# A change to a kernel

A Trainium2 kernel in raw Bass. Each change is traced through the code before it is run; then its result is given, and at the end why.

## The inputs

From the reference program:

~~~python
D_MODEL = 1024
BATCH = 1
SEQ = 1024
DEPTH = 1
FOX_HEADS = 8
FOX_HEAD_DIM = 64
FOX_WIDTH = FOX_HEADS * FOX_HEAD_DIM
Q_BLOCK = 128
RWKV_HEADS = 8
RWKV_HEAD_DIM = 64
RWKV_WIDTH = RWKV_HEADS * RWKV_HEAD_DIM
DECAY_LORA = 64
AAA_LORA = 64
GATE_LORA = 128
LN_X_EPS = 64e-5
N_BRANCHES = 2
SHIFT_WIDTH = 3 * RWKV_WIDTH + DECAY_LORA + AAA_LORA + GATE_LORA
IN_SPLITS = [FOX_WIDTH, 2 * FOX_WIDTH, 3 * FOX_WIDTH, 3 * FOX_WIDTH + FOX_HEADS,
             3 * FOX_WIDTH + FOX_HEADS + SHIFT_WIDTH]
D_IN = 3 * FOX_WIDTH + FOX_HEADS + SHIFT_WIDTH + N_BRANCHES * D_MODEL
RWKV_SPLITS = [RWKV_WIDTH, 2 * RWKV_WIDTH, 3 * RWKV_WIDTH, 3 * RWKV_WIDTH + DECAY_LORA,
               3 * RWKV_WIDTH + DECAY_LORA + AAA_LORA]
N_GROUPS = 4
EXPERTS_PER_GROUP = 8
N_EXPERTS = N_GROUPS * EXPERTS_PER_GROUP
TOP_K = 2
D_EXPERT = 512
MOE_BLOCK = 128
NORM_EPS = 1e-6
kernel_name = 'fox_rwkv7_hmoe_adaln_block'
~~~

The reference program's inputs, by name, type and shape:

~~~text
x: float32 [1, 1024, 1024]
c: float32 [1, 1024]
ada_w: float32 [1, 1024, 6144]
ada_b: float32 [1, 6144]
norm1_g: float32 [1, 1024]
w_in: float32 [1, 1024, 5384]
fox_forget_b: float32 [1, 8]
shift_mu: float32 [1, 1792]
rwkv_w0: float32 [1, 512]
rwkv_w2: float32 [1, 64, 512]
rwkv_a0: float32 [1, 512]
rwkv_a2: float32 [1, 64, 512]
rwkv_g2: float32 [1, 128, 512]
rwkv_k_k: float32 [1, 512]
rwkv_k_a: float32 [1, 512]
rwkv_r_k: float32 [1, 8, 64]
ln_x_g: float32 [1, 512]
ln_x_b: float32 [1, 512]
w_out_fox: float32 [1, 512, 1024]
w_out_rwkv: float32 [1, 512, 1024]
w_o: float32 [1, 1024, 1024]
norm2_g: float32 [1, 1024]
router_group_w: float32 [1, 1024, 4]
router_group_b: float32 [1, 4]
router_expert_w: float32 [1, 1024, 32]
router_expert_b: float32 [1, 32]
exp_w1: float32 [1, 32, 1024, 512]
exp_w3: float32 [1, 32, 1024, 512]
exp_w2: float32 [1, 32, 512, 1024]
final_g: float32 [1024]
~~~

## The kernel

This version passes the check below. Parts that the changes do not touch are left out, as marked.

~~~python
from contextlib import ExitStack
import numpy as np
import concourse.bass as bass
from concourse import mybir
F32 = mybir.dt.float32
F32R = mybir.dt.float32r
I32 = mybir.dt.int32
ALU = mybir.AluOpType
ACT = mybir.ActivationFunctionType
AX = mybir.AxisListType
P = 128
D = 1024
S = 1024
TT = S // P
# ... lines 15 to 18 left out
NC5 = 512
# ... lines 20 to 37 left out
PERIOD = 6
STATIC = 3
BIGS = E // 2 + 1
INNER = (E - STATIC) // PERIOD
INNER_MAX = INNER + 5
# ... lines 43 to 49 left out
class Signals:
# ... lines 51 to 60 left out
    def next_stage(self, stage):
# ... lines 62 to 64 left out
        with self.nc.Block(f"{stage}_cleared") as block:
            @block.gpsimd
            def _(pool):
# ... lines 68 to 72 left out
        self.sig, self.ring = sig, ring
# ... lines 74 to 115 left out
        last = nc.tensor.matmul(out, a_lo, b_hi, start=False, stop=(i == n - 1))
    return last
def front(nc, sig, bank, const, keep, ins, dram, weights):
    h_hi, h_lo, c_silu, mod_bc, ring, w_f = (keep[n] for n in ("h_hi", "h_lo", "c_silu", "mod_bc", "ring", "w_f"))
# ... lines 120 to 125 left out
    with ExitStack() as ctx:
        sb = lambda name, shape, dt=F32: ctx.enter_context(nc.sbuf_tensor(name, shape, dt))
        def over(*specs):
            with ExitStack() as place:
                return [place.enter_context(nc.sbuf_tensor(name, shape, dt)) for name, shape, dt in specs]
# ... lines 131 to 146 left out
        c_col, gb_col, cols, ss, gb_rows = (small[:, int(i):int(j)] for i, j in zip(ends, ends[1:]))
# ... lines 148 to 175 left out
        def _(sp):
# ... lines 177 to 199 left out
        def _(pool):
# ... lines 201 to 207 left out
            pool.dma_start(mod_bc[:, 4, :], ins["norm2_g"].partition_broadcast(P).rearrange("p a n -> p (a n)")).then_inc(sig("g2_in"), 16)
# ... lines 209 to 216 left out
            for m in range(RWKV_TILES + 1):
                if m < RWKV_TILES:
                    i, cols, n = rwkv_part(m)
# ... lines 220 to 223 left out
                    pool.dma_start(shifted[:, m % 2, 0:n], dram["p_rwkv"][i * P:(i + 1) * P, cols]).then_inc(sig(f"prev_in{m % 2}"), 16)
                if m >= 1:
                    i, cols, n = rwkv_part(m - 1)
                    pool.wait_ge(sig("shift_sum"), m)
                    pool.dma_start(dram["p_mix"][i * P:(i + 1) * P, cols], shifted[:, (m - 1) % 2, 0:n]).then_inc(sig(f"mix_out{(m - 1) % 2}"), 16)
# ... lines 229 to 231 left out
        def _(dve):
            link = Link(dve, sig("dve_link_p"))
            tt, stt, ts = nc.vector.tensor_tensor, nc.vector.scalar_tensor_tensor, nc.vector.tensor_scalar
# ... lines 235 to 239 left out
            def shift(m):
                i, cols, n = rwkv_part(m)
# ... lines 242 to 247 left out
                tt(new, new, mu_bc[:, cols], ALU.mult).then_inc(sig("shift_scaled"), 1)
# ... lines 249 to 258 left out
            def mean_square(t):
                dve.wait_ge(sig("x_ss"), t + 1)
                ts(ss[:, t:t + 1], ss[:, t:t + 1], 1.0 / D, EPS, ALU.mult, ALU.add).then_inc(sig("x_ms"), 1)
# ... lines 262 to 264 left out
            def low(n):
                k, half = n % KT, n // KT
                dve.wait_ge(sig("h_hi"), n + 1)
                if by_dve(n):
                    ts(full[:, 2 * (n // 2 % 2), :], flip_bank(n), cols[:, KT + k:KT + k + 1], cols[:, k:k + 1], ALU.mult, ALU.add).then_inc(sig("h_full0"), 1)
# ... lines 270 to 299 left out
            tt(cols, bank[0][:, 0:2 * KT], gb_col[:, 0:2 * KT], ALU.add).then_inc(sig("cols_biased"), 1)
            dve.wait_ge(sig("cols_biased"), 1)
            tt(cols, bank[0][:, 2 * KT:4 * KT], cols, ALU.add).then_inc(sig("cols_sum"), 1)
            dve.wait_ge(sig("cols_sum"), 1)
            stt(out=cols[:, KT:2 * KT], in0=cols[:, KT:2 * KT], scalar=1.0, in1=gb_col[:, 2 * KT:3 * KT], op0=ALU.add, op1=ALU.mult).then_inc(sig("cols_ready"), 1)
# ... lines 305 to 334 left out
            for j in range(len(proj)):
                kind, num, _ = proj[j]
# ... lines 337 to 364 left out
        def _(act):
            def high(j):
# ... lines 367 to 371 left out
                nc.scalar.activation(w_of(w_hi, j)[:, :, 0:n], ring[:, i % 2, :, 0:n], ACT.Copy).then_inc(sig("w_hi"), 1)
            def square(t):
# ... lines 374 to 376 left out
                nc.scalar.activation(sq[:], x_in[:, t, :], ACT.Square, accum_out=ss[:, t:t + 1]).then_inc(sig("x_ss"), 1)
            def features(n):
                k, half = n % KT, n // KT
                act.wait_ge(sig("x_flipped"), n + 1)
                nc.scalar.activation(h_hi[:, k, half * NC5:(half + 1) * NC5], flip_bank(n), ACT.Identity,
                                     scale=cols[:, KT + k:KT + k + 1], bias=cols[:, k:k + 1]).then_inc(sig("h_hi"), 1)
                if not by_dve(n):
                    if n >= 4:
                        act.wait_ge(sig("h_lo"), n - 3)
                    nc.scalar.activation(full[:, 2 * (n // 2 % 2) + 1, :], flip_bank(n), ACT.Identity,
                                         scale=cols[:, KT + k:KT + k + 1], bias=cols[:, k:k + 1]).then_inc(sig("h_full1"), 1)
# ... lines 388 to 394 left out
            nc.scalar.activation(wf_r[:, 0], w_f[:], ACT.Copy).then_inc(sig("wf_hi"), 1)
# ... lines 396 to 398 left out
            for piece in range(KT // 2):
                ks = slice(2 * piece, 2 * piece + 2)
                nc.scalar.activation(w_hi[0][:, ks, :], ring[:, weights.turn["q", 0] % 2, ks, :], ACT.Copy).then_inc(sig("w0_hi"), 1)
# ... lines 402 to 405 left out
            def forget(half):
# ... lines 407 to 413 left out
                nc.scalar.activation(f_abs, f_abs, ACT.Exp, scale=-1.0).then_inc(sig("f_exp"), 1)
                act.wait_ge(sig("f_exp"), half + 1)
                nc.scalar.activation(f_abs, f_abs, ACT.Ln, bias=1.0).then_inc(sig("f_ln"), 1)
                if half:
                    act.wait_ge(sig("ncum"), 2)
                    nc.scalar.activation(f_work[0:H].bitcast(F32R), ncum[:], ACT.Copy).then_inc(sig("ncum_hi"), 1)
# ... lines 420 to 424 left out
            for j, (kind, num, src) in enumerate(proj):
                n = src.shape[2]
                if j == SUM_BEFORE:
                    for i in range(8):
                        act.wait_ge(sig("bc_full"), i + 1)
                        nc.scalar.activation(mod_dst(4 + i), bc_bank(i), ACT.Copy).then_inc(sig("bc_evac"), 1)
                for i in range(8):
# ... lines 432 to 434 left out
                    if kind in ("q", "k"):
# ... lines 436 to 439 left out
                        nc.scalar.activation(stage_r[:, fill % 3, 0, :], ps, ACT.Copy, scale=HD ** -0.5 if kind == "q" else 1.0).then_inc(sig("proj_evac"), 1)
# ... lines 441 to 444 left out
                    else:
# ... lines 446 to 453 left out
                        nc.scalar.activation(stage[:, b, 0:n], ps[:, 0:n], ACT.Sigmoid if kind == "gate" else ACT.Copy).then_inc(sig("proj_evac"), 1)
# ... lines 455 to 470 left out
        def _(pe):
# ... lines 472 to 495 left out
                    last = nc.tensor.transpose(flip_bank(n)[:, t * P:(t + 1) * P], x_in[:, half * HALF + t, k * P:(k + 1) * P], const["ident"][:])
# ... lines 497 to 519 left out
            nc.tensor.transpose(bank[7][:, 0:3 * KT], gb_rows, const["ident"][0:3 * KT, 0:3 * KT]).then_inc(sig("gb_flipped"), 1)
# ... lines 521 to 566 left out
def attend(nc, sig, bank, const, keep, ins, dram, ready, qk_even):
    psum = const["psum"]
# ... lines 569 to 573 left out
    with ExitStack() as ctx:
# ... lines 575 to 601 left out
        def _(sp):
# ... lines 603 to 630 left out
        def _(pool):
# ... lines 632 to 638 left out
        def _(pe):
# ... lines 640 to 670 left out
                        last = nc.tensor.transpose(bank[4 + part][:, i * P:(i + 1) * P], probs[:, e, n % 2, k * P:(k + 1) * P], const["ident"][:])
# ... lines 672 to 699 left out
        def _(act):
            def exponent(e):
                def piece(n):
# ... lines 703 to 707 left out
                    nc.scalar.activation(probs[:, e, n % 2, 0:width(n)], scores(e)[:, 0:width(n)], ACT.Exp,
                                         bias=neg_max[:, e, n:n + 1], accum_out=row_sum[:, e, n:n + 1]).then_inc(sig(f"probs{e}"), 1)
                return piece
            def evacuate(e, part):
                def piece(n):
# ... lines 713 to 718 left out
                    nc.scalar.activation(probs_t[:, e, n % 2, lo:lo + m], bank[4 + part][:, 0:m], ACT.Copy).then_inc(sig(f"probs_t{e}{part}"), 1)
                return piece
            act.wait_ge(sig("att_const"), 2)
            nc.scalar.activation(causal_r[:], causal[:], ACT.Copy).then_inc(sig("mask_r"), 1)
            nc.scalar.activation(ident_r[:], const["ident"][:], ACT.Copy).then_inc(sig("mask_r"), 1)
# ... lines 724 to 730 left out
        def _(dve):
# ... lines 732 to 795 left out
        b.update(w_route=sb("w_route", [P, KT, G + E]), b_route=sb("b_route", [P, G + E]), logits_t=sb("logits_t", [G + E, S]), ms=sb("ow_ms", [P, TT]))
# ... lines 797 to 851 left out
def recur(nc, sig, bank, const, keep, ins, ready, raw, dram, tm_fm, w_out_hi, w_out_lo, late):
    ident, psum = const["ident"], const["psum"]
    PAIRS = H // 2
    with ExitStack() as ctx:
# ... lines 856 to 906 left out
        def slot(h):
# ... lines 908 to 927 left out
        def _(sp):
# ... lines 929 to 1033 left out
        def _(pool):
# ... lines 1035 to 1073 left out
        def _(act):
            def copy(out, ps, name):
                nc.scalar.activation(out, ps, ACT.Copy).then_inc(sig(name), 1)
            def lora_in(t):
# ... lines 1078 to 1083 left out
                nc.scalar.activation(lora[:, P:2 * P], c[:, P:2 * P], ACT.Tanh, scale=0.5).then_inc(sig("lora"), 1)
# ... lines 1085 to 1089 left out
            def decay_tanh(t):
                act.wait_ge(sig("z_biased"), t + 1)
                nc.scalar.activation(sw[:], sw[:], ACT.Tanh, scale=0.5).then_inc(sig("z_tanh"), 1)
            def rate_tanh(t):
                act.wait_ge(sig("a_biased"), t + 1)
                nc.scalar.activation(aa[:], aa[:], ACT.Tanh, scale=0.5).then_inc(sig("a_tanh"), 1)
            def decay_in(t):
# ... lines 1097 to 1099 left out
                nc.scalar.activation(p_in[:], bank[4], ACT.Exp, scale=-EXPM05).then_inc(sig("p_in"), 1)
            def decay_inverse(t):
# ... lines 1102 to 1104 left out
                nc.scalar.activation(p_inv[:], bank[4], ACT.Exp, scale=EXPM05).then_inc(sig("p_inv"), 1)
            def decay_before(t):
# ... lines 1107 to 1109 left out
                nc.scalar.activation(p_ex[:], bank[5], ACT.Exp, scale=-EXPM05).then_inc(sig("p_ex"), 1)
            def chunk_decay(t):
# ... lines 1112 to 1114 left out
                nc.scalar.activation(p_end[:, t % 4, :], bank[4][:, 0:H], ACT.Exp, scale=-EXPM05).then_inc(sig("p_end"), 1)
# ... lines 1116 to 1127 left out
            def key_squares(t):
# ... lines 1129 to 1131 left out
                nc.scalar.activation(sq_k[:], kk[:], ACT.Square).then_inc(sig("kk_sq"), 1)
            def y_squares(t):
# ... lines 1134 to 1136 left out
                nc.scalar.activation(sq_y[:], y[:, t % 2, :], ACT.Square).then_inc(sig("y_sq"), 1)
            def expand(kind):
                def piece(t):
# ... lines 1140 to 1146 left out
                    for b in range(CHUNK // BS):
                        nc.scalar.activation(into[:, :, b * BS:(b + 1) * BS], compact[:, kind], ACT.Copy,
                                             scale=block_mask[:, b:b + 1]).then_inc(sig(f"expanded{kind}"), 1)
# ... lines 1150 to 1262 left out
        def _(pe):
            mm = nc.tensor.matmul
# ... lines 1265 to 1272 left out
            def logits(t):
# ... lines 1274 to 1276 left out
                mm(bank[5], lora_t[0:LORA, 0:P], lora_w[0:LORA, :], start=True, stop=True).then_inc(sig("z_full"), 1)
                mm(bank[4], lora_t[LORA:2 * LORA, 0:P], lora_w[LORA:2 * LORA, :], start=True, stop=True).then_inc(sig("a_full"), 1)
# ... lines 1279 to 1335 left out
            def gates(t):
                pe.wait_ge(sig("gram"), 4 * (t + 1))
                mm(bank[4], lora_t[:, P:2 * P], gate_w[:], start=True, stop=True).then_inc(sig("g_full"), 1)
# ... lines 1339 to 1430 left out
            def branches(t):
                pe.wait_ge(sig("o_fox_lo"), t + 1)
                pe.wait_ge(sig("o_rwkv_lo"), t + 1)
                for half in range(2):
                    cols = slice(half * NC5, (half + 1) * NC5)
# ... lines 1436 to 1501 left out
        def _(dve):
            link = Link(dve, sig("dve_link_r"))
            tt, stt, ts = nc.vector.tensor_tensor, nc.vector.scalar_tensor_tensor, nc.vector.tensor_scalar
            def mark(ins, name, count):
                ins.then_inc(sig(name), 1)
                dve.wait_ge(sig(name), count)
# ... lines 1508 to 1512 left out
            def unit_keys(t):
                r, k, _ = rkv(t)
# ... lines 1515 to 1536 left out
            def rates(t):
                r, k, _ = rkv(t)
# ... lines 1539 to 1541 left out
            def rated_keys(t):
                r, k, _ = rkv(t)
                link(stt(out=kp[:], in0=kp[:], scalar=1.0, in1=k, op0=ALU.add, op1=ALU.mult))
                link(tt(aa[:], aa[:], kk[:], ALU.mult))
            def vectors(i):
                def piece(t):
                    r, k, _ = rkv(t)
# ... lines 1549 to 1551 left out
                    if i == 0:
                        dve.wait_ge(sig("p_ex"), t + 1)
                        stt(out=out, in0=kk[:], scalar=-1.0, in1=p_ex[:], op0=ALU.mult, op1=ALU.mult).then_inc(sig("tm"), 1)
# ... lines 1555 to 1561 left out
            def bonuses(t):
                r, k, _ = rkv(t)
# ... lines 1564 to 1621 left out
            def gate_both(t):
                dve.wait_ge(sig(f"gates_in{t % 2}"), 16 * (t // 2 + 1))
                for half in range(2):
                    cols = slice(half * NC5, (half + 1) * NC5)
# ... lines 1626 to 1629 left out
                    tt(m, bank[4 + 2 * half], g[:, cols], ALU.mult).then_inc(sig("fox_gated"), 1)
# ... lines 1631 to 1676 left out
def load_rows(sp, sig, raw, first, src):
    src = src.rearrange("(k p) n -> p k n", p=P)
    for k in range(0, src.shape[1], 2):
        sp.dma_start(raw[:, first + k:first + k + 2, :], src[:, k:k + 2, :]).then_inc(sig(f"raw_in{(first + k) // 2}"), 16)
def outward(nc, sig, bank, const, keep, ins, dram, late, w_o_hi):
    ident, psum = const["ident"], const["psum"]
    mod_bc, logits = keep["mod_bc"], keep["logits"]
    GE = G + E
    with ExitStack() as ctx:
        x_in, x_mid, h_mid, squares, h_t = (late[n] for n in ("ow_x", "ow_x_mid", "ow_h_mid", "ow_squares", "ow_h_t"))
        w_route, b_route, logits_t, ms = (late[n] for n in ("w_route", "b_route", "logits_t", "ms"))
# ... lines 1688 to 1692 left out
        def _(sp):
            for t in range(TT):
                if t >= 2:
                    sp.wait_ge(sig("x_mid"), t - 1)
# ... lines 1697 to 1703 left out
        def _(pool):
            for t in range(TT):
                pool.wait_ge(sig("ow_ms"), t + 1)
                nc.gpsimd.tensor_tensor(ms[:, t:t + 1], ms[:, t:t + 1], const["neghalf"][:, 0:1], ALU.pow).then_inc(sig("ow_rstd"), 1)
                pool.dma_start(dram["x_mid"][t * P:(t + 1) * P, :], x_mid[:, t % 2, :]).then_inc(sig(f"x_mid_out{t % 2}"), 16)
# ... lines 1709 to 1720 left out
        def _(pe):
# ... lines 1722 to 1756 left out
            def turn_logits(t):
                pe.wait_ge(sig("logits_t"), t + 1)
                nc.tensor.transpose(bank[7][:, t * GE:(t + 1) * GE], logits_t[:, t * P:(t + 1) * P], ident[0:GE, 0:GE]).then_inc(sig("logits_flipped"), 1)
# ... lines 1760 to 1770 left out
        def _(act):
            def copy(out, src, name):
                nc.scalar.activation(out, src, ACT.Copy).then_inc(sig(name), 1)
# ... lines 1774 to 1779 left out
            for s in range(TT + 1):
# ... lines 1781 to 1785 left out
                if s < TT:
                    act.wait_ge(sig("x_mid"), s + 1)
                    if s >= 1:
                        act.wait_ge(sig("h_ss"), s)
                    nc.scalar.activation(squares[:], x_mid[:, s % 2, :], ACT.Square, accum_out=ms[:, s:s + 1]).then_inc(sig("h_ss"), 1)
# ... lines 1791 to 1794 left out
        def _(dve):
            tt, stt, ts = nc.vector.tensor_tensor, nc.vector.scalar_tensor_tensor, nc.vector.tensor_scalar
# ... lines 1797 to 1799 left out
            def residual(t):
# ... lines 1801 to 1807 left out
                tt(xm, w_o_banks(t), mod_bc[:, 0, :], ALU.mult).then_inc(sig("w_o_read"), 1)
                dve.wait_ge(sig("w_o_read"), t + 1)
                tt(xm, xm, x_in[:, t % 2, :], ALU.add).then_inc(sig("x_mid"), 1)
                dve.wait_ge(sig("h_ss"), t + 1)
                ts(ms[:, t:t + 1], ms[:, t:t + 1], 1.0 / D, EPS, ALU.mult, ALU.add).then_inc(sig("ow_ms"), 1)
                dve.wait_ge(sig("ow_rstd"), t + 1)
                stt(out=by_turn(hm), in0=by_row(xm), scalar=ms[:, t:t + 1], in1=by_row(mod_bc[:, 2, :]), op0=ALU.mult, op1=ALU.mult).then_inc(sig("h_scaled"), 1)
                dve.wait_ge(sig("h_scaled"), t + 1)
                tt(by_turn(hm), by_turn(hm), by_row(mod_bc[:, 1, :]), ALU.add).then_inc(sig("h_mid"), 1)
# ... lines 1817 to 1828 left out
def routing(nc, sig, bank, const, keep, dram):
    logits, dest, pair_w = keep["logits"], keep["dest"], keep["pair_w"]
    psum = const["psum"]
    BIG = 1024.0
    with ExitStack() as ctx:
        sb = lambda name, shape, dt=F32: ctx.enter_context(nc.sbuf_tensor(name, shape, dt))
        ones = sb("rt_ones", [P, P])
        before = sb("rt_before", [P, P])
# ... lines 1837 to 1893 left out
    def route_pool(pool):
        link = Link(pool, sig("pool_link_t"))
        count = lambda ap, pattern, base=0, cm=0: link(nc.gpsimd.iota(ap, pattern, base=base, channel_multiplier=cm, allow_small_or_imprecise_dtypes=True))
# ... lines 1897 to 1907 left out
        count(size_bias[:], [[-1, E]])
        for e in range(STATIC):
            link(nc.gpsimd.memset(size_bias[:, e:e + 1], float(E * S << STATIC - e)))
# ... lines 1911 to 1913 left out
        count(steps[:], [[MAIN, S // MAIN]])
        count(rounds[:], [[PERIOD, PERIOD]])
        count(own[:, 0:1], [[1, 1]], 0, 1)
        count(own[:, 1:2], [[1, 1]], -E, 1)
# ... lines 1918 to 1921 left out
        count(iota_r[:], [[1, MAIN]])
        count(iota_u[:], [[1, UNITS_ALL]])
        count(pair[:], [[S, 2], [P, TT]], 1, 1)
# ... lines 1925 to 1930 left out
        for par in range(2):
            link(nc.gpsimd.tensor_copy(idx[:, 0, par:par + 1], keep["row_token"][:, par:par + 1]))
            nc.gpsimd.tensor_tensor(keep["ex_spare"][:], const["neghalf"][:, 0:1], const["neghalf"][:, 0:1], ALU.mult)
            pool.indirect_dma_start(x_in[:, par, :], None, dram["h_mid"], bass.IndirectOffsetOnAxis(ap=idx[:, 0, par:par + 1], axis=0),
                                    bounds_check=S - 1, oob_is_err=False).then_inc(sig(f"x_in_e{par}"), 16)
    def route_act(act):
        act.wait_ge(sig("rt_gshift"), 1)
        nc.scalar.activation(gexp[:], gexp[:], ACT.Exp).then_inc(sig("rt_gexp"), 1)
# ... lines 1939 to 1949 stand in the diff
                last = nc.tensor.matmul(bank[2][0:UNITS_ALL, 0:MAIN], of_unit[:, j, t, :], of_row[:, j, t, :],
                                        start=(j == 0 and t == 0), stop=(j == 1 and t == TT - 1))
        last.then_inc(sig("by_unit_full"), 1)
        pe.wait_ge(sig("by_unit"), 1)
        pick = const["ident"][0:UNITS_ALL]
        for i in range(P // REST):
            nc.tensor.matmul(bank[4][i * REST:(i + 1) * REST, 0:E], by_unit[:, 0:REST], pick[:, 1:UNITS_BASE:2], start=True, stop=True)
        for i in range(P // MAIN):
            rows = slice(i * MAIN, (i + 1) * MAIN)
            nc.tensor.matmul(bank[3][rows, 0:E], by_unit[:], pick[:, 0:UNITS_BASE:2], start=True, stop=True)
            last = nc.tensor.matmul(bank[3][rows, E:BLOCKS], by_unit[:], pick[:, UNITS_BASE:UNITS_BASE + BLOCKS - E], start=True, stop=True)
# ... lines 1961 to 1966 stand in the diff
        gl = logits[:, :, 0:G]
        def first_hot(out, vals, top, iota, low, n):
            link(tt(out, vals, bt(top, n), ALU.is_equal))
            dve.wait_ge(sig("rt_counts"), 1)
            link(stt(out=out, in0=out, scalar=-BIG, in1=be(iota, n), op0=ALU.mult, op1=ALU.add))
            link(red(idx[:], out, AX.X, ALU.min))
            link(tt(out, be(low, n), bt(idx[:], n), ALU.is_equal))
# ... lines 1974 to 1981 left out
        link(stt(out=el[:], in0=hot[:, 0], scalar=2.0 * NEG, in1=el[:], op0=ALU.mult, op1=ALU.add))
# ... lines 1983 to 1991 left out
        link(nc.vector.reciprocal(pair_w[:, :, 0], gsum[:]))
        tt(pair_w[:, :, 1], pair_w[:, :, 0], best[:, 1, :], ALU.mult).then_inc(sig("pair_w"), 1)
# ... lines 1994 to 1998 left out
        link(stt(out=size[:], in0=total, scalar=float(E), in1=size_bias[:], op0=ALU.mult, op1=ALU.add))
# ... lines 2000 to 2002 left out
        link(stt(out=column[:], in0=order[:], scalar=2.0, in1=column_bias[:], op0=ALU.mult, op1=ALU.add))
        link(stt(out=column[:], in0=is_small[:], scalar=float(STATIC - E), in1=column[:], op0=ALU.mult, op1=ALU.add))
# ... lines 2005 to 2012 left out
        link(stt(out=diff[:], in0=column[:], scalar=float(P), in1=over_row[:], op0=ALU.mult, op1=ALU.subtract))
# ... lines 2014 to 2044 left out
        link(stt(out=taken[:], in0=token_f[:], scalar=0.0, in1=free_row[:], op0=ALU.is_equal, op1=ALU.mult))
        link(stt(out=token_f[:], in0=token_f[:], scalar=1.0, in1=taken[:], op0=ALU.subtract, op1=ALU.add))
# ... lines 2047 to 2055 left out
        def rows_out(f, shares, bias, into):
            link(stt(out=taken[:], in0=f[:], scalar=0.0, in1=free_row[:], op0=ALU.is_equal, op1=ALU.mult))
# ... lines 2058 to 2062 left out
        rows_out(half_f, 2.0, own[:, 2:3], keep["row_half"])
        rows_out(rest_f, 4.0, own[:, 3:4], keep["row_quarter"])
# ... lines 2065 to 2073 left out
def experts(nc, sig, bank, const, keep, ins, dram, out):
    psum, ident = const["psum"], const["ident"]
# ... lines 2076 to 2078 left out
    D4 = D // 4
    x_in, idx, spare, x_t, sig_m, sig_r = (keep[n] for n in ("ex_x", "ex_idx", "ex_spare", "ex_x_t", "ex_sig_m", "ex_sig_r"))
    route_pool, route_act, route_pe, route_dve = routing(nc, sig, bank, const, keep, dram)
    with ExitStack() as ctx:
        sb = lambda name, shape, dt=F32: ctx.enter_context(nc.sbuf_tensor(name, shape, dt))
        hid_m = sb("ex_hid_m", [P, FH])
        hid_r = sb("ex_hid_r", [P, P])
        hid_t = sb("ex_hid_t", [P, FH + P])
        y = sb("ex_y", [P, 2, NC5])
        y_rest = sb("ex_y_rest", [P, D4])
# ... lines 2089 to 2094 stand in the diff
        firsts = w13[:, 0].rearrange("p j k n -> p (j k n)").rearrange("p (t n) -> p t n", t=TT)
# ... lines 2096 to 2102 stand in the diff
                return c // per * times + more
            return i * (PERIOD // per * times) + (c // per * times + more)
        def near(blk, by):
            return blk[0], blk[1] + by
        def big(blk):
            return blk[1] % 2 == 0 or first_blocks(blk, 2)
        def rest_number(blk, times=1, more=0):
            if first_blocks(blk, 2):
                return blk[1] * times + more
            return number(blk, 2, times, times + more)
        def first_blocks(blk, n):
            return blk[0] is None and blk[1] < n
        def slots(eng, slot):
            for n in range(STATIC):
                slot((None, n), (None, n - 1) if n else None, (None, n + 1))
            eng.wait_ge(sig("blocks"), 1)
            inner = eng.value_load(blocks[0:1, 0:1], min_val=INNER, max_val=INNER_MAX)
            with eng.Fori(0, inner) as i:
                for c in range(STATIC, STATIC + PERIOD):
                    slot((i, c), (i, c - 1), (i, c + 1))
            for c in range(STATIC, PERIOD + 2):
                slot((inner, c), (inner, c - 1), (inner, c + 1) if c < PERIOD + 1 else None)
            return inner
        @block.sync
        def _(sp):
# ... lines 2128 to 2130 left out
            def next_up(blk):
                e = expert_of(blk)
                sp.wait_ge(sig("x_flipped"), number(near(blk, -BUFS), 1, 1, 2))
                up_weights(blk, e)
            def next_down(blk):
                e = expert_of(blk)
                sp.wait_ge(sig("hid_flipped"), number(near(blk, -BUFS), 1, 1, 2))
                load_down(sp, sig, keep, ins, blk[1] % BUFS, e)
            def expert_of(blk):
                at = number(blk, 1, 1, 1)
                place = blocks[0:1, at:at + 1] if isinstance(at, int) else blocks[0:1, bass.ds(at, 1)]
                return sp.value_load(place, min_val=0, max_val=E - 1)
            for n in range(STATIC):
                if n == STATIC - 1:
                    for par in range(2):
                        sp.wait_ge(sig(f"x_in_e{par}"), 16)
# ... lines 2147 to 2149 left out
            inner = sp.value_load(blocks[0:1, 0:1], min_val=INNER, max_val=INNER_MAX)
            e = expert_of((None, STATIC))
            sp.wait_ge(sig("first_gate"), 1)
            load_up(sp, sig, keep, ins, 0, 0, e)
            sp.wait_ge(sig("rest_done"), 1)
            load_up(sp, sig, keep, ins, 0, 1, e)
            with sp.Fori(0, inner) as i:
# ... lines 2157 to 2166 stand in the diff
            sp.wait_ge(sig("y_rest_out"), rest_number(near(end, -1), 16, 16))
            sp.dma_start(mod_bc[:, 4, :], ins["final_g"].rearrange("(a n) -> a n", a=1).partition_broadcast(P).rearrange("p a n -> p (a n)")).then_inc(sig("fg_in"), 16)
            for q in range(2):
                sp.wait_ge(sig(f"y_out{q}"), number(end, 2, 16, 16))
            for t in range(TT):
# ... lines 2172 to 2190 stand in the diff
                par = blk[1] % 2
                pool.wait_ge(sig("x_flipped"), number(blk, 1, 1, -1))
                at = index(0, keep["row_token"], blk, "idx_in", number(blk, 1, 1, -1))
                pool.indirect_dma_start(x_in[:, par, :], None, dram["h_mid"], at, bounds_check=S - 1,
# ... lines 2195 to 2207 stand in the diff
                if ahead:
                    gather(near(blk, 2))
                if before:
                    store(before)
                if not behind:
                    store(blk)
            route_pool(pool)
            for n in range(STATIC):
                if n == 1:
                    pool.wait_ge(sig("rows_out"), 2)
                slot((None, n), (None, n - 1) if n else None, (None, n + 1))
            pool.wait_ge(sig("blocks"), 1)
            inner = pool.value_load(blocks[0:1, 0:1], min_val=INNER, max_val=INNER_MAX)
            with pool.Fori(0, inner) as i:
                for c in range(STATIC, STATIC + PERIOD):
                    slot((i, c), (i, c - 1), (i, c + 1))
            for c in range(STATIC, PERIOD + 2):
                slot((inner, c), (inner, c - 1), (inner, c + 1) if c < PERIOD + 1 else None, c < PERIOD)
            end = (inner, PERIOD + 1)
# ... lines 2227 to 2239 stand in the diff
            def flip_x(blk):
                pe.wait_ge(sig(f"x_in_e{blk[1] % 2}"), number(blk, 2, 16, 16))
                for k in range(KT):
                    last = nc.tensor.transpose(psum[:, k * P:(k + 1) * P], x_in[:, blk[1] % 2, k * P:(k + 1) * P], ident[:])
                last.then_inc(sig("x_flipped"), 1)
            def up_main(blk):
                b, ps = blk[1] % BUFS, bank[2 + blk[1] % 2]
                if not first_blocks(blk, 2):
                    pe.wait_ge(sig("hidden_m"), number(blk, 1, 1, -1))
                for j in range(2):
                    pe.wait_ge(sig(f"w{1 + 2 * j}_in{b}"), number(blk, 3, 16, 16))
                    for k in range(KT):
                        for h in range(2):
                            last = mm(ps[h * MAIN:(h + 1) * MAIN, j * FH:(j + 1) * FH], x_t[:, k, 0:MAIN], w13[:, b, j, k, h * FH:(h + 1) * FH],
                                      start=(k == 0), stop=(k == KT - 1))
                    if j == 0 and first_blocks(blk, 1):
                        rest_of(0, 0).then_inc(sig("first_gate"), 1)
                last.then_inc(sig("main_done"), 1)
            def rest_of(b, j):
                if j == 0:
                    pe.wait_ge(sig("blocks"), 1)
                for k in range(KT):
                    for r in range(FK):
                        h, c = r // 2, r % 2
                        last = mm(bank[5][r * REST:(r + 1) * REST, j * P:(j + 1) * P], x_t[:, k, MAIN:MAIN + REST],
                                  w13[:, b, j, k, h * FH + c:(h + 1) * FH:2], start=(k == 0), stop=(k == KT - 1))
                return last
            def up_rest(blk):
                b = blk[1] % BUFS
                if first_blocks(blk, 1):
                    rest_of(0, 1).then_inc(sig("rest_done"), 1)
                    return
                pe.wait_ge(sig("hidden_r"), rest_number(blk))
                for k in range(KT):
                    for r in range(FK):
                        h, c = r // 2, r % 2
                        last = mm(bank[5][r * REST:(r + 1) * REST, 0:2 * P].rearrange("p (j n) -> p j n", j=2), x_t[:, k, MAIN:MAIN + REST],
                                  w13[:, b, :, k, h * FH + c:(h + 1) * FH:2], start=(k == 0), stop=(k == KT - 1))
                last.then_inc(sig("rest_done"), 1)
            def down(blk, main_bank=6):
                b = blk[1] % BUFS
                pe.wait_ge(sig("hid_t"), number(blk, 1, 1, 1))
                pe.wait_ge(sig(f"w2_in{b}"), number(blk, 3, 16, 16))
                if not first_blocks(blk, 1):
                    pe.wait_ge(sig("y_main"), number(blk))
                for k in range(FK):
                    for half in range(2):
                        last = mm(bank[main_bank][half * MAIN:(half + 1) * MAIN, :], hid_tm[:, k % 2, k // 2, :],
                                  w2[b][:, k, half * NC5:(half + 1) * NC5], start=(k == 0), stop=(k == FK - 1))
                last.then_inc(sig("main_down"), 1)
                if big(blk):
                    if not first_blocks(blk, 1):
                        pe.wait_ge(sig("y_rest"), rest_number(blk))
                    for k in range(FK):
                        for r in range(4):
                            last = mm(bank[7][r * REST:(r + 1) * REST, 0:D4], hid_tr[:, k, :], w2[b][:, k, r * D4:(r + 1) * D4],
                                      start=(k == 0), stop=(k == FK - 1))
                    last.then_inc(sig("rest_down"), 1)
# ... lines 2298 to 2310 stand in the diff
                    last = nc.tensor.transpose(bank[4][:, c * P:(c + 1) * P], hid_m[:, c * P:(c + 1) * P], ident[:])
                if big(blk):
                    pe.wait_ge(sig("hidden_r"), rest_number(blk, 1, 1))
                    last = nc.tensor.transpose(bank[4][:, FH:FH + P], hid_r[:], ident[:])
                last.then_inc(sig("hid_flipped"), 1)
# ... lines 2316 to 2322 stand in the diff
                return nc.scalar.activation(out, src, ACT.Copy)
            def x_copy(blk):
                act.wait_ge(sig("x_flipped"), number(blk, 1, 1, 1))
                rows = MAIN + REST if big(blk) else MAIN
                copy(x_t[:, :, 0:rows], psum[:, 0:D].rearrange("p (k t) -> p k t", k=KT)[:, :, 0:rows]).then_inc(sig("x_t"), 1)
            def slot(blk, before, behind):
                if not before:
                    x_copy(blk)
                act.wait_ge(sig("main_done"), number(blk, 1, 1, 1))
                nc.scalar.activation(sig_m[:], bank[2 + blk[1] % 2][:, 0:FH], ACT.Sigmoid).then_inc(sig("sig_m"), 1)
                if big(blk):
                    act.wait_ge(sig("rest_done"), rest_number(blk, 1, 1))
                    nc.scalar.activation(sig_r[:], bank[5][:, 0:P], ACT.Sigmoid).then_inc(sig("sig_r"), 1)
                if behind:
                    x_copy(behind)
            route_act(act)
            for h in range(2):
                rows = slice(h * MAIN, (h + 1) * MAIN)
                copy(gate_m[rows, :], mod_bc[rows, 3, h * NC5:(h + 1) * NC5]).then_inc(sig("gate_rows"), 1)
# ... lines 2342 to 2357 stand in the diff
                dve.wait_ge(sig(f"sig_{kind}"), count)
                nc.vector.tensor_tensor(sigm[:], ps[:, 0:n], sigm[:], ALU.mult).then_inc(sig(f"silu_{kind}"), 1)
                dve.wait_ge(sig(f"silu_{kind}"), count)
                nc.vector.tensor_tensor(hidden[:].rearrange("p (c q) -> p q c", c=q), ps[:, n:2 * n].rearrange("p (q c) -> p q c", c=q),
                                        sigm[:].rearrange("p (q c) -> p q c", c=q), ALU.mult).then_inc(sig(f"hidden_{kind}"), 1)
            def move_y(blk, main_bank=6):
                dve.wait_ge(sig("main_down"), number(blk, 1, 1, 1))
# ... lines 2365 to 2381 stand in the diff
                if not behind:
                    move_y(blk, 0)
            route_dve(dve)
            dve.wait_ge(sig("gate_rows"), 6)
            slots(dve, slot)
            tt, stt, ts = nc.vector.tensor_tensor, nc.vector.scalar_tensor_tensor, nc.vector.tensor_scalar
            dve.wait_ge(sig("cb_x_in"), 16)
            dve.wait_ge(sig("fg_in"), 16)
# ... lines 2390 to 2410 stand in the diff
        def _(pool):
            nc.gpsimd.memset(const["ident"][:], 0.0).then_inc(sig("const_set"), 1)
            nc.gpsimd.memset(const["ones"][:], 1.0).then_inc(sig("const_set"), 1)
            nc.gpsimd.memset(const["neghalf"][:], -0.5).then_inc(sig("const_set"), 1)
            pool.wait_ge(sig("const_set"), 1)
            nc.gpsimd.affine_select(out=const["ident"][:], in_=const["ident"][:], compare_op=ALU.not_equal, fill=1.0,
                                    base=0, pattern=[[-1, P]], channel_multiplier=1).then_inc(sig("const_set"), 1)
            pool.wait_ge(sig("const_set"), 4)
def build(nc, ins, out):
    dram = {
        "p_rwkv": nc.dram_tensor("p_rwkv", (S + 1, SHIFT), F32, kind="Internal").ap(),
        "p_mix": nc.dram_tensor("p_mix", (S, SHIFT), F32, kind="Internal").ap(),
        "qk": nc.dram_tensor("qk", (2, 2, W, S), F32, kind="Internal").ap(),
        "v": nc.dram_tensor("v", (S, W), F32, kind="Internal").ap(),
        "ncum": nc.dram_tensor("ncum", (H, 2, S), F32, kind="Internal").ap(),
        "blocks_u": nc.dram_tensor("blocks_u", (H, P // BS * BLOCK_PITCH), F32, kind="Internal").ap(),
        "blocks_x": nc.dram_tensor("blocks_x", (2 * UNITS * BS * BS,), F32, kind="Internal").ap(),
        "o_fox_t": nc.dram_tensor("o_fox_t", (W, S), F32, kind="Internal").ap(),
        "o_rwkv": nc.dram_tensor("o_rwkv", (S, W), F32, kind="Internal").ap(),
        "gates": nc.dram_tensor("gates", (S, 2 * D), F32, kind="Internal").ap(),
        "x_mid": nc.dram_tensor("x_mid", (S, D), F32, kind="Internal").ap(),
        "h_mid": nc.dram_tensor("h_mid", (S, D), F32, kind="Internal").ap(),
        "pair_rows": nc.dram_tensor("pair_rows", (2 * S, D), F32, kind="Internal").ap(),
    }
    with ExitStack() as ctx:
        sig = Signals(nc, ctx)
        psum = ctx.enter_context(nc.psum_tensor("psum", [P, 8 * NC5], F32))
        bank = [psum[:, i * NC5:(i + 1) * NC5] for i in range(8)]
        sb = lambda name, shape, dt=F32: ctx.enter_context(nc.sbuf_tensor(name, shape, dt))
        const = {"ident": sb("ident", [P, P]), "ones": sb("ones", [P, P]), "neghalf": sb("neghalf", [P, H]), "psum": psum}
        keep = {"mod_bc": sb("mod_bc", [P, 5, D])}
        const["gate_row"] = keep["mod_bc"][:, 3, 0:NC5]
# ... lines 2443 to 2520 left out
~~~

## The check

Each version is built for the chip and then run in the instruction-level simulator with its race detector on. The run must end, and the outputs must be finite and agree with the reference within bounds. A version can fail by a data race, a semaphore race, a deadlock, NaN or inf, wrong values, a read of memory that it has not written, or a refusal by the build. The simulator fills memory that was never written with NaN and refuses most reads of bytes that still belong to an earlier tile.

## Change 1, to the kernel above

~~~diff
--- before.py
+++ after.py
@@ -1939,11 +1939,15 @@
         act.wait_ge(sig("rt_ratio"), 1)
         nc.scalar.activation(best[:, 1, :], best[:, 1, :], ACT.Exp).then_inc(sig("rt_ratio_exp"), 1)
     def route_pe(pe):
+        def idle_products(n):
+            for _ in range(n):
+                nc.tensor.matmul(bank[7], const["ident"][:], keep["mod_bc"][:, 3, 0:NC5], start=True, stop=True)
         pe.wait_ge(sig("rt_const"), 1)
         pe.wait_ge(sig("rt_both"), 1)
         all_tiles = both[:].rearrange("p t e -> p (t e)")
         nc.tensor.matmul(bank[0][:, 0:TT * E], before[:], all_tiles, start=True, stop=True).then_inc(sig("ranks"), 1)
         nc.tensor.matmul(bank[1][:, 0:TT * E].rearrange("p (e t) -> p e t", t=TT), ones[:], both[:].rearrange("p t e -> p e t"), start=True, stop=True).then_inc(sig("totals"), 1)
+        idle_products(9)
         for j in range(2):
             pe.wait_ge(sig("of_place"), 2 * (j + 1))
             for t in range(TT):
@@ -1961,6 +1965,7 @@
         last.then_inc(sig("pairs_flipped"), 1)
         pe.wait_ge(sig("held"), 1)
         nc.tensor.matmul(bank[5][0:1, 0:BLOCKS], held[0:BLOCKS, 0:1], const["ident"][0:BLOCKS, 0:BLOCKS], start=True, stop=True).then_inc(sig("table_flipped"), 1)
+        idle_products(4)
     def route_dve(dve):
         link = Link(dve, sig("dve_link_t"))
         tt, stt, ts, red = nc.vector.tensor_tensor, nc.vector.scalar_tensor_tensor, nc.vector.tensor_scalar, nc.vector.tensor_reduce
@@ -2089,6 +2094,7 @@
         ms = sb("cb_ms", [P, TT])
         mod_bc, pair_w = keep["mod_bc"], keep["pair_w"]
         gate_m, gate_r = mod_bc[:, 0, 0:NC5], mod_bc[:, 0, NC5:NC5 + D4]
+        spread = mod_bc[:, 1, :].rearrange("p (j t q) -> p j t q", j=2, t=TT // 2)
         hid_tm = hid_t[:, 0:FH].rearrange("p (c h t) -> p c h t", c=2, h=2)
         hid_tr = hid_t[:, FH:FH + P].rearrange("p (k t) -> p k t", k=FK)
         x_mid = w13[:, 2].rearrange("p j k n -> p (j k n)").rearrange("p (t n) -> p t n", t=TT)
@@ -2096,7 +2102,11 @@
         seconds = w13[:, 1].rearrange("p j k n -> p (j k n)").rearrange("p (t n) -> p t n", t=TT)
         squares = x_in[:, 0, :]
         block = ctx.enter_context(nc.Block("experts"))
-        LATE = (TT - 2, TT - 1)
+        def by_pe(t):
+            return t % 2 == 0
+        def cb_sum(t):
+            first = (t + 2) % 8
+            return psum[:, first * NC5:(first + 2) * NC5]
         def number(blk, per=1, times=1, more=0):
             i, c = blk
             if i is None:
@@ -2157,10 +2167,12 @@
                 for c in range(STATIC, STATIC + PERIOD):
                     next_up((i, c + 1))
                     next_down((i, c))
-            for c in range(STATIC, PERIOD + 2):
-                if c < PERIOD + 1:
-                    next_up((inner, c + 1))
+            for c in range(STATIC, PERIOD):
+                next_up((inner, c + 1))
                 next_down((inner, c))
+            next_down((inner, PERIOD))
+            next_up((inner, PERIOD + 1))
+            next_down((inner, PERIOD + 1))
             end = (inner, PERIOD + 1)
             sp.wait_ge(sig("main_done"), number(end, 1, 1, -1))
             sp.dma_start(x_mid, dram["x_mid"].rearrange("(t p) n -> p t n", p=P)).then_inc(sig("cb_x_in"), 16)
@@ -2172,19 +2184,18 @@
                 sp.dma_start(firsts[:, t, :], dram["pair_rows"][t * P:(t + 1) * P, :]).then_inc(sig(f"cb_rows_in{t}"), 16)
                 sp.dma_start(seconds[:, t, :], dram["pair_rows"][S + t * P:S + (t + 1) * P, :]).then_inc(sig(f"cb_rows_in{t}"), 16)
             for t in range(TT):
-                if t in LATE:
-                    sp.wait_ge(sig("cb_late"), LATE.index(t) + 1)
-                else:
-                    sp.wait_ge(sig("cb_out"), t + 1)
+                sp.wait_ge(sig("cb_out"), t + 1)
                 sp.dma_start(out[0, t * P:(t + 1) * P, :], x_mid[:, t, :]).then_inc(sig("out_done"), 16)
             sp.wait_ge(sig("out_done"), 16 * TT)
         @block.gpsimd
         def _(pool):
-            def index(kind, table, blk, name, count):
+            def index(kind, table, blk, name, count, source=None):
                 at, par = number(blk), blk[1] % 2
                 src = table[:, at:at + 1] if isinstance(at, int) else table[:, bass.ds(at, 1)]
                 nc.gpsimd.tensor_copy(idx[:, kind, par:par + 1], src).then_inc(sig(name), 1)
                 pool.wait_ge(sig(name), count)
+                if source:
+                    pool.wait_ge(sig(source), count)
                 nc.gpsimd.tensor_tensor(spare[:], const["neghalf"][:, 0:1], const["neghalf"][:, 0:1], ALU.mult)
                 return bass.IndirectOffsetOnAxis(ap=idx[:, kind, par:par + 1], axis=0)
             def gather(blk):
@@ -2195,13 +2206,15 @@
                                         oob_is_err=False).then_inc(sig(f"x_in_e{par}"), 16)
             def store(blk):
                 par = blk[1] % 2
-                pool.wait_ge(sig("y_main"), number(blk, 1, 1, 1))
-                at = index(1, keep["row_half"], blk, "idx_main", number(blk, 1, 1, 1))
+                if not first_blocks(blk, 2):
+                    pool.wait_ge(sig(f"y_out{par}"), number(blk, 2, 16))
+                at = index(1, keep["row_half"], blk, "idx_main", number(blk, 1, 1, 1), "y_main")
                 pool.indirect_dma_start(dram["pair_rows"].rearrange("r (a n) -> (r a) n", a=2), at, y[:, par, :], None,
                                         bounds_check=4 * S - 1, oob_is_err=False).then_inc(sig(f"y_out{par}"), 16)
                 if big(blk):
-                    pool.wait_ge(sig("y_rest"), rest_number(blk, 1, 1))
-                    at = index(2, keep["row_quarter"], blk, "idx_rest", rest_number(blk, 1, 1))
+                    if not first_blocks(blk, 2):
+                        pool.wait_ge(sig("y_rest_out"), rest_number(blk, 16))
+                    at = index(2, keep["row_quarter"], blk, "idx_rest", rest_number(blk, 1, 1), "y_rest")
                     pool.indirect_dma_start(dram["pair_rows"].rearrange("r (a n) -> (r a) n", a=4), at, y_rest[:], None,
                                             bounds_check=8 * S - 1, oob_is_err=False).then_inc(sig("y_rest_out"), 16)
             def slot(blk, before, behind, ahead=True):
@@ -2227,13 +2240,9 @@
             for q in range(2):
                 pool.wait_ge(sig(f"y_out{q}"), number(end, 2, 16, 16))
             pool.wait_ge(sig("y_rest_out"), rest_number(near(end, -1), 16, 16))
-            pool.wait_ge(sig("fg_in"), 16)
             for t in range(TT):
                 pool.wait_ge(sig("cb_ms"), t + 1)
                 nc.gpsimd.tensor_tensor(ms[:, t:t + 1], ms[:, t:t + 1], const["neghalf"][:, 0:1], ALU.pow).then_inc(sig("cb_rstd"), 1)
-                if t >= 1 and t - 1 not in LATE:
-                    pool.wait_ge(sig("cb_normal"), t)
-                    nc.gpsimd.tensor_tensor(x_mid[:, t - 1, :], x_mid[:, t - 1, :], mod_bc[:, 4, :], ALU.mult).then_inc(sig("cb_out"), 1)
         @block.tensor
         def _(pe):
             mm = nc.tensor.matmul
@@ -2298,13 +2307,15 @@
             def slot(blk, before, behind):
                 if not before:
                     flip_x(blk)
+                if not behind:
+                    down(before)
                 pe.wait_ge(sig("x_t"), number(blk, 1, 1, 1))
                 up_main(blk)
                 if big(blk):
                     up_rest(blk)
                 if behind:
                     flip_x(behind)
-                if before:
+                if before and behind:
                     down(before)
                 pe.wait_ge(sig("hidden_m"), number(blk, 1, 1, 1))
                 for c in range(2):
@@ -2316,7 +2327,22 @@
                 if not behind:
                     down(blk, 0)
             route_pe(pe)
-            slots(pe, slot)
+            end = (slots(pe, slot), PERIOD + 1)
+            pe.wait_ge(sig("spread"), TT)
+            pe.wait_ge(sig("cb_x_in"), 16)
+            halves = [slice(h * NC5, (h + 1) * NC5) for h in range(2)]
+            for t in range(0, TT, 2):
+                if t == TT // 2:
+                    pe.wait_ge(sig("y_rest"), rest_number(near(end, -1), 1, 1))
+                    pe.wait_ge(sig("y_main"), number(end, 1, 1, 1))
+                for cols in halves:
+                    mm(cb_sum(t)[:, cols], ident[:], x_mid[:, t, cols], start=True, stop=False)
+            for t in range(0, TT, 2):
+                pe.wait_ge(sig(f"cb_rows_in{t}"), 32)
+                for cols in halves:
+                    mm(cb_sum(t)[:, cols], spread[:, 0, t // 2, :], firsts[:, t, cols], start=False, stop=False)
+                    last = mm(cb_sum(t)[:, cols], spread[:, 1, t // 2, :], seconds[:, t, cols], start=False, stop=True)
+                last.then_inc(sig("cb_sum"), 1)
         @block.scalar
         def _(act):
             def copy(out, src):
@@ -2342,16 +2368,19 @@
             for i in range(4):
                 rows = slice(i * REST, (i + 1) * REST)
                 copy(gate_r[rows, :], mod_bc[rows, 3, i * D4:(i + 1) * D4]).then_inc(sig("gate_rows"), 1)
+            act.wait_ge(sig("pair_w"), 1)
+            for j in range(2):
+                for t in range(0, TT, 2):
+                    nc.scalar.activation(spread[:, j, t // 2, :], ident[:], ACT.Copy, scale=pair_w[:, t, j:j + 1]).then_inc(sig("spread"), 1)
             slots(act, slot)
-            for t in range(TT + 1):
-                if t < TT:
-                    act.wait_ge(sig("cb_x"), t + 1)
-                    if t >= 1:
-                        act.wait_ge(sig("cb_ss"), t)
-                    nc.scalar.activation(squares, x_mid[:, t, :], ACT.Square, accum_out=ms[:, t:t + 1]).then_inc(sig("cb_ss"), 1)
-                if t >= 1 and t - 1 not in LATE:
-                    act.wait_ge(sig("cb_rstd"), t)
-                    nc.scalar.activation(x_mid[:, t - 1, :], x_mid[:, t - 1, :], ACT.Copy, scale=ms[:, t - 1:t]).then_inc(sig("cb_normal"), 1)
+            for t in range(TT):
+                if by_pe(t):
+                    act.wait_ge(sig("cb_sum"), t // 2 + 1)
+                else:
+                    act.wait_ge(sig("cb_x"), t // 2 + 1)
+                if t >= 1:
+                    act.wait_ge(sig("cb_ss"), t)
+                nc.scalar.activation(squares, cb_sum(t) if by_pe(t) else x_mid[:, t, :], ACT.Square, accum_out=ms[:, t:t + 1]).then_inc(sig("cb_ss"), 1)
         @block.vector
         def _(dve):
             def silu(blk, kind, sigm, ps, n, hidden, q, count):
@@ -2365,17 +2394,22 @@
                 if not first_blocks(blk, 2):
                     dve.wait_ge(sig(f"y_out{blk[1] % 2}"), number(blk, 2, 16))
                 nc.vector.tensor_tensor(y[:, blk[1] % 2, :], bank[main_bank], gate_m, ALU.mult).then_inc(sig("y_main"), 1)
+            def move_rest(blk):
+                dve.wait_ge(sig("rest_down"), rest_number(blk, 1, 1))
+                if not first_blocks(blk, 1):
+                    dve.wait_ge(sig("y_rest_out"), rest_number(blk, 16))
+                nc.vector.tensor_tensor(y_rest[:], bank[7][:, 0:D4], gate_r, ALU.mult).then_inc(sig("y_rest"), 1)
             def slot(blk, before, behind):
+                if not behind:
+                    move_y(before)
+                    move_rest(before)
                 silu(blk, "m", sig_m, bank[2 + blk[1] % 2], FH, hid_m, 2, number(blk, 1, 1, 1))
                 if big(blk):
                     silu(blk, "r", sig_r, bank[5], P, hid_r, 1, rest_number(blk, 1, 1))
-                if before:
+                if before and behind:
                     move_y(before)
-                if before and big(before):
-                    dve.wait_ge(sig("rest_down"), rest_number(before, 1, 1))
-                    if not first_blocks(before, 1):
-                        dve.wait_ge(sig("y_rest_out"), rest_number(before, 16))
-                    nc.vector.tensor_tensor(y_rest[:], bank[7][:, 0:D4], gate_r, ALU.mult).then_inc(sig("y_rest"), 1)
+                    if big(before):
+                        move_rest(before)
                 dve.wait_ge(sig("hid_flipped"), number(blk, 1, 1, 1))
                 n = FH + P if big(blk) else FH
                 nc.vector.tensor_copy(hid_t[:, 0:n], bank[4][:, 0:n]).then_inc(sig("hid_t"), 1)
@@ -2390,21 +2424,23 @@
             def combined(t):
                 dve.wait_ge(sig(f"cb_rows_in{t}"), 32)
                 stt(out=x_mid[:, t, :], in0=firsts[:, t, :], scalar=pair_w[:, t, 0:1], in1=x_mid[:, t, :], op0=ALU.mult, op1=ALU.add).then_inc(sig("cb_first"), 1)
-                dve.wait_ge(sig("cb_first"), t + 1)
+                dve.wait_ge(sig("cb_first"), t // 2 + 1)
                 stt(out=x_mid[:, t, :], in0=seconds[:, t, :], scalar=pair_w[:, t, 1:2], in1=x_mid[:, t, :], op0=ALU.mult, op1=ALU.add).then_inc(sig("cb_x"), 1)
             def mean_square(t):
                 dve.wait_ge(sig("cb_ss"), t + 1)
                 ts(ms[:, t:t + 1], ms[:, t:t + 1], 1.0 / D, EPS, ALU.mult, ALU.add).then_inc(sig("cb_ms"), 1)
             def final(t):
                 dve.wait_ge(sig("cb_rstd"), t + 1)
-                stt(out=x_mid[:, t, :], in0=x_mid[:, t, :], scalar=ms[:, t:t + 1], in1=mod_bc[:, 4, :], op0=ALU.mult, op1=ALU.mult).then_inc(sig("cb_late"), 1)
-            for t in range(TT):
-                combined(t)
-                if t >= 1:
-                    mean_square(t - 1)
-            final(LATE[0])
-            mean_square(TT - 1)
-            final(LATE[1])
+                stt(out=x_mid[:, t, :], in0=cb_sum(t) if by_pe(t) else x_mid[:, t, :], scalar=ms[:, t:t + 1], in1=mod_bc[:, 4, :],
+                    op0=ALU.mult, op1=ALU.mult).then_inc(sig("cb_out"), 1)
+            for t in range(0, TT, 2):
+                combined(t + 1)
+                mean_square(t)
+                if t >= 2:
+                    final(t - 1)
+                final(t)
+                mean_square(t + 1)
+            final(TT - 1)
 def constants(nc, sig, const):
     with nc.Block("constants") as block:
         @block.gpsimd
~~~

### Trace

1. Hunks in order.
 - route_pe: `idle_products(9)` and `(4)` write bank 7 and read ident and `mod_bc[:, 3, 0:NC5]`.
 - `spread` names `mod_bc[:, 1, :]`. `by_pe` and `cb_sum` replace `LATE`; `cb_sum` covers psum bank pairs.
 - sp swaps the last `next_up` and `next_down(6)`. The output waits become `cb_out` only.
 - Pool `index` takes `source`. `store` waits `y_out`/`y_rest_out` first and `y_main`/`y_rest` later. The pool's share of the final scaling goes.
 - PE: in the last slot `down(before)` moves first. Even-tile sums are then accumulated in PSUM.
 - ACT: 8 writes of `spread`, and a new square loop.
 - DVE: `move_rest` is split out, the last slot is reordered, and the final loop is new.

2. Idle products. Does bank 7 hold anything live? The other banks printed in route_pe are 0, 1, 2, 3, 4 and 5. Bank 7 last held the flipped logits of the earlier stage, and routing reads `logits` from keep; `rt_both`, awaited first, comes after them. The next user of bank 7 is `down`, on the same PE, where the Trainium skill's TensorE page says matmuls start and complete in program order. Output is 512 fp32, one bank. `mod_bc[:, 3]` is also read by the `gate_rows` copies, and no printed line of this stage writes it. Legal and ordered.

3. `spread`: 2 × 4 × 128 = 1024 columns, which fits slot 1 exactly. Slot 1's last printed reader is `by_row(mod_bc[:, 1, :])` in outward, an earlier stage. Slots 0, 3 and 4 are the others used in experts. ACT writes after `act.wait_ge(sig("pair_w"), 1)`. That increment sits on the write of `pair_w[:, :, 1]`, and `[:, :, 0]` was linked before it. Could the wait block ACT before its slots? The routing exponentials are issued earlier in `route_act`, so DVE can reach `pair_w`. Increments are 2 × 4 = 8 and PE waits `TT` = 8. Each block is a diagonal of weights, so `spread.T @ firsts` scales rows as wanted. A copy with a [P,1] scale is already used in `expand`.

4. sp swap, with c = 6 and 7 of the tail. `next_down(6)` waits hid_flipped for block 4, which PE issues after `down(3)`, so w2 buffer 0 is free. `next_up(7)` waits for x_flipped of block 5, issued after the up products of block 4, so w13 buffer 1 is free. Neither wait needs something that the other load supplies, so no cycle arises. The number of loads per buffer is unchanged.

5. `store`: is the index row overwritten while an earlier scatter still reads it? The old `y_main` wait implied this through DVE's `y_out` wait. Now block 2 waits `y_out0` at 2//2·16 = 16, the scatter of block 0. Block 3 waits `y_out1` at 16. In the loop with c = 4: 48i + 32, both earlier even scatters plus whole periods. For the rests, block 2 waits `rest_number(blk, 16)` = 16 + 16 = 32, the scatters of blocks 0 and 1; block 4 waits 48. Blocks 0 and 1 use different `par`, so no wait is needed.

6. Are `row_half` and `row_quarter` written when the pool now reads them earlier? The first `store` comes in slot 1, after `pool.wait_ge(sig("rows_out"), 2)`, and `rows_out` is called twice. The increments' lines are left out; the count of 2 agrees with the two calls. The `source` wait uses the same count as the index name: number + 1 for `y_main`, rest_number + 1 for `y_rest`. The scatter still follows its data.

7. Last slot, end = (inner, 7). PE runs `down(6)` first: hid_t(6) comes from DVE slot 6, and `y_main` at number(6) means `move_y(5)`, also in slot 6. DVE slot 7 opens with `move_y(6)` and `move_rest(6)`, needing main_down and rest_down from that `down(6)`. Their `y_out0` and `y_rest_out` counts need the scatters of block 4, which the pool issued in slot 5. PE then does up_main(7), whose sigmoid and silu follow. `hid_t` is overwritten only after hid_flipped(7), later than `down(6)` on PE. Block 6 is even, so the unguarded `move_rest` is right. No cycle is left.

8. PSUM sums. t = 0 → banks 2, 3; t = 2 → 4, 5; t = 4 → 6, 7; t = 6 → (8 % 8) = 0, 1. Is each free?
 - Banks 2, 3: PE awaited `hidden_m` of block 7 before its hid transposes, which covers ACT's sigmoid and DVE's reads.
 - Bank 4: `down(7, 0)` awaited hid_t(7). Bank 5: hidden_r(6) was awaited.
 - Banks 6, 7 and 0: the waits at t == 4, `y_rest` = 3i + 3 + 2 = 3i + 5 (rests of blocks 0, 1, 2, 4, 6 plus 3 a period) and `y_main` = 6i + 8.
 - Bank 1: x_t(7) was awaited.

9. Accumulation groups: each half is its own bank, and one group is open per bank. The PSUM page warns that two open groups in one bank × quadrant clear one another; here each start clears only its own bank. The order per bank is start on `x_mid`, then firsts, then seconds.

10. Data for PE: `cb_x_in` ≥ 16 for x_mid, and `cb_rows_in{t}` ≥ 32 is both loads in full. DVE's `combined` writes odd tiles only, PE reads even ones. Does `final(0)` overwrite `x_mid[:, 0]` under a PE read? It follows cb_rstd → cb_ms → cb_ss → cb_sum, which is after the last matmul of that tile.

11. ACT and DVE counts. ACT: cb_sum 1, cb_x 1, cb_sum 2, cb_x 2, … 4, 4. DVE trip 0: combined(1) (cb_first ≥ 1, cb_x 1), mean_square(0), final(0), mean_square(1). Trip t = 2: combined(3), mean_square(2), final(1), final(2), mean_square(3). After t = 6: final(7). Finals run 0, 1, …, 7, so sp's `cb_out` ≥ t + 1 names the right tile. ACT t = 3 needs cb_x 2 from combined(3), which needs only cb_ss 2 before it: no deadlock.

12. PSUM sharing in that loop: DVE's final(0) reads banks 2, 3 after ACT's square of tile 0 ended. ACT's next PSUM tile is in 4, 5. ACT's square of 2 ends (cb_ss 3) before final(2). The stt has one PSUM input, as the PSUM page requires; the scalar is in SBUF.

13. Removed pool work: its `fg_in` wait goes with its read of `mod_bc[:, 4]`. DVE, the reader now, keeps `dve.wait_ge(sig("fg_in"), 16)`. `squares` is x_in slot 0, whose last PE flip precedes cb_sum.

14. Weighing: no fault was found. The riskiest access is PE's early write of banks 6, 7, 0 and 1, closed by the `y_rest` and `y_main` waits at `t == TT // 2`. Next is the pool's earlier index copy, closed by the new `y_out`/`y_rest_out` waits and `rows_out`. The forecast is that the version should pass.

Verdict before the run: it passes the check (chance of passing: 86 in 100).

### Result

The version passed the check. It also gave the right result on a Trainium2 chip.

## Why change 1 passed

A near version failed with a data race:

~~~text
RaceCondition: Single-core race (core 0)
WRITE(ex_idx) without proper synchronization with prior op READ(ex_idx) that updates y_out0 to 32, but this WRITE only waited on y_out0 >= 16.
Prior Instruction I-14029 :  PL DMACopy out=[dt.float32@pair_rows_set:[[512, 4096], [1, 512]]] in=[dt.float32@ex_y_set:[[1024, 128], [1, 512]], dt.int32@ex_idx_set+2:[[6, 128], [1, 1]], R[Pool_val_4095_14027]] queue=qPoolDynamic mode=Copy oob_is_err=False cce_op=AluOpType.bypass single_packet=False ant_dge_precooked=False  update:S[y_out0]+=16
[cut]
~~~

From that version to this one:

~~~diff
--- before.py
+++ after.py
@@ -2207,8 +2207,12 @@
             def store(blk):
                 par = blk[1] % 2
+                if not first_blocks(blk, 2):
+                    pool.wait_ge(sig(f"y_out{par}"), number(blk, 2, 16))
                 at = index(1, keep["row_half"], blk, "idx_main", number(blk, 1, 1, 1), "y_main")
                 pool.indirect_dma_start(dram["pair_rows"].rearrange("r (a n) -> (r a) n", a=2), at, y[:, par, :], None,
                                         bounds_check=4 * S - 1, oob_is_err=False).then_inc(sig(f"y_out{par}"), 16)
                 if big(blk):
+                    if not first_blocks(blk, 2):
+                        pool.wait_ge(sig("y_rest_out"), rest_number(blk, 16))
                     at = index(2, keep["row_quarter"], blk, "idx_rest", rest_number(blk, 1, 1), "y_rest")
                     pool.indirect_dma_start(dram["pair_rows"].rearrange("r (a n) -> (r a) n", a=4), at, y_rest[:], None,
~~~

The weakest place is `store`. Hiding the index copy under compute moves the `y_main` wait behind `nc.gpsimd.tensor_copy(idx[:, kind, par:par + 1], src)`. In the old kernel that wait came first and carried DVE's `y_out` wait in `move_y`, so the copy followed the end of the previous scatter that read the same index column.

The new `pool.wait_ge(sig(f"y_out{par}"), number(blk, 2, 16))` restores that order. Block 4 in the first trip needs 48·0 + 32 = 32, the two even scatters of blocks 0 and 2.

The near version differs by the two guarded waits. Its message names a write to `ex_idx` against the scatter that takes `y_out0` to 32, with only 16 waited for. The read is at `ex_idx_set+2`, which is kind 1, parity 0: block 2's scatter, and the write is likely block 4's copy. The 16 likely reached Pool through `y_main`, since `move_y` of block 2 waits for 16. The message covers the `y_out` wait; the `y_rest_out` wait closes the same hazard on kind 2, not run alone.

The rule comes from the message, and the Trainium skill's DMA page agrees: a completion semaphore, here at its full count, gives the order.

The trace in hindsight. The forecast was right. Step 5 decided it: it asked whether an index row is overwritten under a scatter and closed it with 16 for block 2, 48i + 32 for c = 4, and 32 and 48 for the rests; all recount.

Step 11 is false in "needs only cb_ss 2 before it": ahead of `cb_x` 2, DVE also passes `final(0)` with `cb_rstd` ≥ 1, then `cb_rows_in3` ≥ 32 and `cb_first` ≥ 2. No cycle follows.

Step 6 rested on left-out `rows_out` increments, as it said. Step 4's buffers rest on the left-out `BUFS`; the counts `number(blk, 3, 16, 16)` fit 3. Step 2 rested partly on unseen copies of `logits`. The pass settles these for the simulator, and the chip run gave the right result.

To carry over. When a wait on computed data is moved behind an index copy, check which earlier indirect DMA still reads that index column, and find a wait on that DMA's full completion count before the copy.
